# A change to a kernel

A Trainium2 kernel in raw Bass. Each change is traced through the code before it is run; then its result is given, and at the end why.

## The inputs

From the reference program:

~~~python
D_MODEL = 1024
BATCH = 1
SEQ = 2048
DEPTH = 1
D_G = D_MODEL // 4
N_GROUPS = 5
D_MIX = N_GROUPS * D_G
N_SUB = 4
HEAD_DIM = D_G // N_SUB
CONV_A = 3
CONV_D = 31
CHUNK = 128
POOL_WINDOWS = (2, 4, 8, 16)
MEM_LEN = 256
LN_EPS = 1e-5
DEEPNORM_ALPHA = (2.0 * DEPTH) ** 0.25
DEEPNORM_BETA = (8.0 * DEPTH) ** -0.25
SPLIT_SIZES = (D_G, D_G, D_G, D_G, D_G, D_G, D_G, D_G, D_G, D_MIX)
D_IN = sum(SPLIT_SIZES)
SPLIT_OFFSETS = tuple(int(o) for o in np.cumsum(SPLIT_SIZES)[:-1])
N_META = 16
GRID_W = 64
Q_BLOCK = 128
ROPE_THETA = 10000.0
MLA_HEADS = 4
Q_LORA = 256
KV_LORA = 128
NOPE_DIM = 128
ROPE_DIM = 64
V_DIM = 128
QK_DIM = NOPE_DIM + ROPE_DIM
GQA_HEADS = 4
GQA_KV_HEADS = 2
GQA_DIM = 128
AXIAL_HALF = GQA_DIM // 2
MLA_WIDTH = MLA_HEADS * V_DIM
GQA_WIDTH = GQA_HEADS * GQA_DIM
MIX_WIDTH = MLA_WIDTH + GQA_WIDTH
IN_SPLITS = (Q_LORA, KV_LORA, ROPE_DIM, GQA_HEADS * GQA_DIM, GQA_KV_HEADS * GQA_DIM, GQA_KV_HEADS * GQA_DIM)
IN_COLS = sum(IN_SPLITS)
def setup_inputs(seed=0):
    out = dict(first_inputs(seed))
    for name, value in second_inputs(seed + 1).items():
        if name != "x":
            out[name + "_2"] = value
    return out
def setup_inputs(seed=0):
    import zlib
    import numpy as np
    out = dict(_drawn_inputs(seed))
    spreads = {}
    factors = {'sg_ln_g': 5.808,
     'sg_ln_b': 6.113,
     'sg_b': 3.312,
     'pool_scale': 2.736,
     'cc_dw_b': 3.941,
     'cc_ln_g': 3.944,
     'cc_ln_b': 3.445,
     'g_q_gqa_2': 3.469,
     'g_k_gqa_2': 3.15,
     'b_router_2': 3.089,
     'b_gate_up_2': 8.0,
     'b_down_2': 6.446,
     'ln2_b_2': 2.85}
    for name, (base, spread) in spreads.items():
        noise = np.random.default_rng([zlib.crc32(name.encode()), seed]).standard_normal(out[name].shape)
        drawn = base * np.exp(spread * noise) if base else spread * noise
        out[name] = __import__('jax').numpy.asarray(drawn.astype(out[name].dtype))
    for name, factor in factors.items():
        out[name] = (out[name] * factor).astype(out[name].dtype)
    return out
~~~

## The kernel

This version passes the check below. Parts that the changes do not touch are left out, as marked.

~~~python
import itertools
from contextlib import ExitStack, nullcontext
import numpy as np
import concourse.bass as bass
from concourse import mybir
ALU = mybir.AluOpType
ACT = mybir.ActivationFunctionType
AX = mybir.AxisListType.X
F32 = mybir.dt.float32
F32R = mybir.dt.float32r
I32 = mybir.dt.int32
U32 = mybir.dt.uint32
S = 2048
# ... lines 14 to 17 left out
NE = 32
CAP = 2048
GT = 52
# ... lines 21 to 37 left out
        at, held = {}, {}
# ... lines 39 to 46 left out
        self.sem = since.sem if since else nc.alloc_semaphore(name)
# ... lines 48 to 55 left out
    def at(self, *name):
        return self.sem, self.value[name]
class Loads:
    def __init__(self, nc, name, since=None):
        self.sem = since.sem if since else nc.alloc_semaphore(name)
# ... lines 61 to 64 left out
    def at(self, n):
        return self.sem, self.base + 16 * n
class Gate:
    def __init__(self, nc):
        self.over = {e: nc.alloc_semaphore(f"over_{e}") for e in ("pe", "dve", "act", "pool", "sp")}
# ... lines 70 to 79 left out
    nc.sync.sem_inc(G.over["sp"], 1)
    for eng in (nc.tensor, nc.vector, nc.scalar, nc.gpsimd, nc.sync):
# ... lines 82 to 88 left out
def mixer_stage(nc, A, banks, yTd, ident, eps_ln, ctx):
    M = Stage()
    M.A, M.yTd, M.ident, M.eps = A, yTd, ident, eps_ln
    def sb(name, shape, dt=F32):
        return ctx.enter_context(nc.sbuf_tensor("m_" + name, shape, dt))
    M.raw = sb("raw", [128, 3, 2048])
    M.xh = sb("xh", [128, 2, 8, CH], F32R)
    M.xl = sb("xl", [128, 2, 8, CH], F32R)
    M.wh = sb("wh", [128, 2, 8, 256], F32R)
    M.wl = sb("wl", [128, 2, 8, 256], F32R)
# ... lines 99 to 138 left out
    def pair(*k):
        return [k + (0,), k + (1,)]
# ... lines 141 to 143 left out
    for c in range(4):
# ... lines 145 to 152 left out
        gt = pair("gt", c)
# ... lines 154 to 156 left out
        def lows(k):
            return [("lo",) + u + (i,) for u in units_behind(M, c, k) for i in range(2)]
# ... lines 159 to 186 left out
    at = M.place[M.groups[n]]
# ... lines 188 to 204 left out
    sp, A = nc.sync, M.A
# ... lines 206 to 240 left out
        b, _, before = bank[key]
# ... lines 242 to 288 left out
    def project(c, k, between=None):
# ... lines 290 to 368 left out
def mixer_act(nc, M):
    act, ps, v, a, A = nc.scalar, M.ps, M.v, M.a, M.A
# ... lines 371 to 380 left out
    def product(*key):
        act.wait_ge(*filled(M, key))
        return ps[M.bank[key][0]]
    def high(u):
        kind, c, k = u
        n = M.place[u]
        act.wait_ge(M.rawld[n % 3].sem, 16 * (n // 3 + 1))
        if kind == "x" and c >= 2:
            act.wait_ge(*filled(M, ("p", c - 2, 13, 1)))
        if kind == "w" and M.turn_of[u] >= 2:
            act.wait_ge(*filled(M, ("p",) + M.groups[M.turn_of[u] - 2][1:] + (1,)))
        for i, (r, hi, lo) in enumerate(split_halves(M, u)):
            act.copy(hi, r).then_inc(*a.step("hi", *u, i))
# ... lines 394 to 400 left out
    nb, sm = M.st[:, 4:8], M.st[:, 8:12]
    def weigh(c, m):
# ... lines 403 to 405 left out
        for h in range(4):
            p = ps[M.bank[("s", c, m, h % 2)][0]]
            t = act.activation(M.pe_[:, h, :], p[:, (h // 2) * 256:(h // 2 + 1) * 256], ACT.Exp,
                               bias=nb[:, h:h + 1], scale=0.125, accum_out=sm[:, h:h + 1])
# ... lines 410 to 422 left out
    def gate(c, k, behind):
# ... lines 424 to 434 left out
    for c in range(4):
# ... lines 436 to 496 left out
        for j in range(2):
            act.activation(M.acc[:, j, :], M.acc[:, j, :], ACT.Silu, bias=M.pc[:, PC_CLB + j:PC_CLB + j + 1],
                           scale=M.pc[:, PC_CLG + j:PC_CLG + j + 1]).then_inc(*a.step("silu", c, j))
# ... lines 500 to 520 left out
def mixer_dve(nc, M):
    dve, ps, v, a, g = nc.vector, M.ps, M.v, M.a, M.g
    st, pc = M.st, M.pc
    def product(*key):
        dve.wait_ge(*filled(M, key))
        return ps[M.bank[key][0]]
    def softmax(c, m):
        mx, nb, sm, rc = st[:, 0:4], st[:, 4:8], st[:, 8:12], st[:, 12:16]
# ... lines 529 to 532 left out
        dve.tensor_scalar(nb, mx, -0.125, None, ALU.mult).then_inc(*v.step("nb", c, m))
# ... lines 534 to 538 left out
    def window(c, j):
# ... lines 540 to 543 left out
        for i in range(2):
            lo = 64 * i
            src = (M.tmp2, M.tmp3)[j][:, i, :]
# ... lines 547 to 556 left out
    def low(u):
        for i, (r, hi, lo) in enumerate(split_halves(M, u)):
            dve.wait_ge(*a.at("hi", *u, i))
            dve.tensor_tensor(lo, r, hi.bitcast(F32), ALU.subtract).then_inc(*v.step("lo", *u, i))
    def lows(c, k):
        for u in units_behind(M, c, k):
            low(u)
    def gated(c, k):
        for j in range(2):
            y = 2 * (k - 9) + j
            dve.wait_ge(*a.at("p", c, k, j))
            if k == 9:
                dve.wait_ge(*v.at("p", c, 1, j))
            if k == 10:
                dve.wait_ge(*v.at("gu", c, j))
            dve.tensor_tensor(M.yT[:, y, :], M.yT[:, y, :], M.tmp2[:, j, 0:CH], ALU.mult).then_inc(*v.step("gated", c, k, j))
# ... lines 573 to 674 left out
def mixer_pool(nc, M):
# ... lines 676 to 680 left out
    def sums(c, j):
# ... lines 682 to 684 left out
        src, w = M.Ct[:, j, :], 1
        for i in range(2 if j == 0 else 4):
# ... lines 687 to 690 left out
            src = out
# ... lines 692 to 706 left out
def join_stage(nc, A, banks, yTd, h0d, w2r, eps_ln, since, ctx):
    J = Stage()
    J.A, J.yTd, J.h0d, J.w2r, J.eps = A, yTd, h0d, w2r, eps_ln
    def sb(name, shape, dt=F32):
        return ctx.enter_context(nc.sbuf_tensor("j_" + name, shape, dt))
# ... lines 712 to 722 left out
    first = [("y", i, q) for i in range(2) for q in range(2)] + [("wo", k) for k in range(10)]
# ... lines 724 to 726 left out
    for i in range(17):
        now, back = i < 16, i >= 1
        ahead = i + 2 < 16
# ... lines 730 to 748 left out
def join_sync(nc, J):
    sp, A = nc.sync, J.A
    def rows(i):
        if i >= 2:
            sp.wait_ge(*J.v.at("y", i - 2, 1))
        lo = i % 2 * 128
        sp.dma_start(J.yr[:, i % 2], J.yTd[i // 2, :, :, lo:lo + 128]).then_inc(*J.yld[i % 2].more())
# ... lines 756 to 786 left out
        b, _, before = J.bank[("out", i, n)]
# ... lines 788 to 814 left out
def join_act(nc, J):
# ... lines 816 to 819 left out
    def high(i):
        act.wait_ge(J.yld[i % 2].sem, 16 * (i // 2 + 1))
        if i >= 2:
            act.wait_ge(*filled(J, ("out", i - 2, 1)))
        for q in range(2):
            act.copy(J.yh[:, i % 2, 5 * q:5 * q + 5].rearrange("p a b -> p (a b)"),
                     J.yr[:, i % 2, 5 * q:5 * q + 5].rearrange("p a b -> p (a b)")).then_inc(*a.step("y", i, q))
# ... lines 827 to 843 left out
def join_dve(nc, J):
    dve, v, a, g = nc.vector, J.v, J.a, J.g
    def low(i):
        for q in range(2):
            dve.wait_ge(*a.at("y", i, q))
            dve.tensor_tensor(J.yl[:, i % 2, 5 * q:5 * q + 5].rearrange("p a b -> p (a b)"),
                              J.yr[:, i % 2, 5 * q:5 * q + 5].rearrange("p a b -> p (a b)"),
                              J.yh[:, i % 2, 5 * q:5 * q + 5].rearrange("p a b -> p (a b)").bitcast(F32), ALU.subtract).then_inc(*v.step("y", i, q))
# ... lines 852 to 887 left out
            dve.tensor_tensor(y, y, J.LN[:, 1, :], ALU.add).then_inc(*v.step("first", i - 1, 1))
# ... lines 889 to 896 left out
def join_pool(nc, J):
    pool, g, v = nc.gpsimd, J.g, J.v
    pool.wait_ge(J.lnld.sem, J.lnld.n)
    def scale(i, q, x):
# ... lines 901 to 905 left out
            pool.tensor_tensor(x, x, J.LN[0:n, 3, :], ALU.add).then_inc(*g.step("add", i, q))
# ... lines 907 to 917 left out
    P = Stage()
    P.A, P.h0d, P.qTd, P.kTd, P.vd, P.ident, P.eps = A, h0d, qTd, kTd, vd, ident, eps_rms
    def sb(name, shape, dt=F32):
        return ctx.enter_context(nc.sbuf_tensor("p_" + name, shape, dt))
    P.w2r, P.early = w2r, early
    P.w2h = sb("w2h", [128, 8, 1472], F32R)
    P.w2l = sb("w2l", [128, 8, 1472], F32R)
    P.wqb = sb("wqb", [128, 2, 768])
    P.wkvb = sb("wkvb", [128, 1024])
    P.pc = sb("pc", [128, 3])
    P.gg = sb("gg", [128, 2, 128])
    P.ht = sb("ht", [128, 2, 1024])
    P.hTh = sb("hTh", [128, 2, 8, 128], F32R)
    P.hTl = sb("hTl", [128, 2, 8, 128], F32R)
    P.qt = sb("qt", [128, 2, 10, 128], F32R)
    P.kt = sb("kt", [128, 2, 7, 128], F32R)
    P.st = sb("st", [128, 32])
    P.ra, P.rb = w2r[:, 0, 0:1024], w2r[:, 1, 0:1024]
    P.vt = w2r[:, 2, 0:768].rearrange("p (a b) -> p a b", a=6)
    P.sq, P.an = w2r[:, 3, 0:256], w2r[:, 4, 0:384]
    P.rp = w2r[:, 3, 256:1024].rearrange("p (a b) -> p a b", a=2)
    P.aT = w2r[:, 4, 384:768].rearrange("p (a b) -> p a b", a=3)
    P.ps, P.full = banks.ap, banks.full
    P.tiles = [(n, t, rows_of(t), t < 16) for n, t in enumerate(TILES)]
# ... lines 942 to 958 left out
    P.bank = banks.turns(z, (0, 1, 2, 3, 4)) | banks.turns(b, (5, 6, 7))
    P.a, P.v, P.g = Steps(nc, "", a, since.a), Steps(nc, "", v, since.v), Steps(nc, "", g, since.g)
    P.const = Loads(nc, "p_const")
    P.htld = [Loads(nc, f"p_ht{i}") for i in range(2)]
    P.rpld = [Loads(nc, f"p_rp{i}") for i in range(2)]
    P.vtst, P.ktst, P.qtst = Loads(nc, "p_vt"), Loads(nc, "p_kt"), Loads(nc, "p_qt")
# ... lines 965 to 970 left out
    sp, A = nc.sync, P.A
# ... lines 972 to 1008 left out
def project_pe(nc, P):
    pe, ps, v, a, g, ident = nc.tensor, P.ps, P.v, P.a, P.g, P.ident
    def opened(*key):
        b, _, before = P.bank[key]
# ... lines 1013 to 1020 left out
        for hf in range(2):
# ... lines 1022 to 1106 left out
    def product(*key):
        act.wait_ge(*filled(P, key))
        return ps[P.bank[key][0]]
# ... lines 1110 to 1113 left out
        for hf in range(2):
# ... lines 1115 to 1124 left out
        before = None
# ... lines 1126 to 1178 left out
def project_dve(nc, P):
# ... lines 1180 to 1182 left out
    def low(lo, src, hi):
        return dve.tensor_tensor(lo, src, hi.bitcast(F32), ALU.subtract)
    def turn(n):
# ... lines 1186 to 1188 left out
        for hf in range(2):
            ks = slice(4 * hf, 4 * hf + 4)
# ... lines 1191 to 1254 left out
    pool, g, v, A = nc.gpsimd, P.g, P.v, P.A
# ... lines 1256 to 1292 left out
            def sb(name, shape, dt=F32):
                return life.enter_context(nc.sbuf_tensor("a_" + name, shape, dt))
# ... lines 1295 to 1309 left out
        for to, h in ((self.K0, 0), (self.KR, 4)):
            sp.dma_start(to[:, :, 15 * 128:S].bitcast(F32), kTd[:, h, :, 15 * 128:S].rearrange("z p n -> p z n")).then_inc(*on.more())
def attend_stage(nc, A, banks, qTd, kTd, vd, od, ident, early, ctx):
    P = Stage()
    P.early = early
    P.qTd, P.kTd, P.vd, P.od, P.ident = qTd, kTd, vd, od, ident
    def sb(name, shape, dt=F32):
        return ctx.enter_context(nc.sbuf_tensor("a_" + name, shape, dt))
    sb("early", [128, 43136 // 4])
    P.K = [early.K0, sb("K1", [128, 2, L], F32R)]
    P.KR, P.V, P.oT, P.o, P.sc, P.rec = early.KR, early.V, early.oT, early.o, early.sc, early.rec
    P.Q = sb("Q", [128, 2, 2, S], F32R)
    P.QR = sb("QR", [128, 2, S], F32R)
    P.P = sb("P", [128, 2, L])
    P.PT = sb("PT", [128, 2, NT, 512])
    P.ps, P.full = banks.ap, banks.full
    P.steps = [(h, i) for h in range(8) for i in range(16)]
    N = len(P.steps)
    P.N = N
# ... lines 1329 to 1352 left out
    P.bank = banks.turns(s, (0, 1, 2, 3, 4)) | banks.turns(t, (5, 6)) | banks.turns(o, (7,))
    P.v, P.a = Steps(nc, "attend_vector", v), Steps(nc, "attend_scalar", a)
    P.kld, P.vld, P.qld, P.ost = ([Loads(nc, f"a_{n}{i}") for i in range(2)] for n in ("K", "V", "Q", "o"))
    P.first = Loads(nc, "a_first")
# ... lines 1357 to 1362 left out
    G, z = (m - 5) // 4, (m - 5) % 4
    return G, list(range(4 * z, 4 * z + 4)) + ([16] if z == 3 else [])
def attend_sync(nc, P):
    sp, qTd, kTd, vd = nc.sync, P.qTd, P.kTd, P.vd
# ... lines 1367 to 1401 left out
    for G in range(P.N // 4):
# ... lines 1403 to 1412 left out
def attend_pe(nc, P):
    pe, ps, v, a, ident = nc.tensor, P.ps, P.v, P.a, P.ident
    def opened(*key):
        b, _, before = P.bank[key]
# ... lines 1417 to 1419 left out
    def scores(m, c):
        h, i = P.steps[m]
        lo, w = SCW[c]
        qs = slice(i * 128, (i + 1) * 128)
# ... lines 1424 to 1469 left out
        G, tiles = value_tiles(m)
# ... lines 1471 to 1481 left out
def attend_act(nc, P):
    act, ps, v, a = nc.scalar, P.ps, P.v, P.a
    for m in range(P.N + 6):
# ... lines 1485 to 1492 left out
        if m < P.N:
            scale = SQK_M if P.steps[m][0] < 4 else SQK_G
# ... lines 1495 to 1509 left out
def attend_dve(nc, P):
    dve, ps, v, a = nc.vector, P.ps, P.v, P.a
    for m in range(P.N + 6):
# ... lines 1513 to 1544 left out
        if m >= 9 and m % 4 == 1 and m // 4 - 2 < P.N // 4:
# ... lines 1546 to 1551 left out
            dve.tensor_tensor(P.o[:, G % 2], p[:, :].rearrange("p (k d) -> p k d", k=4),
                              P.rec[:, G % 3, :].unsqueeze(2).to_broadcast([128, 4, 128]), ALU.mult).then_inc(*v.step("u", G))
class Route:
# ... lines 1555 to 1561 stand in the diff
    P.A, P.h0d, P.od, P.h1d, P.sumd, P.tabd, P.R, P.ident, P.eps_ln, P.eps_rms = A, h0d, od, h1d, sumd, tabd, R, ident, eps_ln, eps_rms
    def sb(name, shape, dt=F32):
        return ctx.enter_context(nc.sbuf_tensor("o_" + name, shape, dt))
    P.wor = sb("wor", [128, 2, 1024])
    P.woh = sb("woh", [128, 8, 1024], F32R)
    P.wol = sb("wol", [128, 8, 1024], F32R)
    P.wr = sb("wr", [128, 8, 32])
    P.go = sb("go", [128, 1024])
    P.LN = sb("LN", [128, 2, 1024])
    P.br = sb("br", [128, 32])
    P.erow = sb("erow", [128, 32])
    P.before = sb("before", [128, 128])
    P.ones = sb("ones", [128, 128])
    P.tokid = sb("tokid", [128, 16], I32)
    P.thr = sb("thr", [128, 15])
    P.zt = sb("zt", [128, NE * CAP // 128, 2], I32)
    P.zrow = sb("zrow", [128, 1024])
    P.pair = sb("pair", [128, 16, 4, 2], I32)
    P.slot = sb("slot", [128, 16, 4], U32)
    P.pos = sb("pos", [128, 16, 4])
    P.idf = sb("idf", [128, 16, 4])
    P.ob = sb("ob", [128, 3, 1024])
    P.hb = sb("hb", [128, 3, 1024])
    P.h1 = sb("h1", [128, 3, 1024])
    P.oTh = sb("oTh", [128, 2, 8, 128], F32R)
    P.oTl = sb("oTl", [128, 2, 8, 128], F32R)
    P.hT = sb("hT", [128, 2, 8, 128])
    P.sq = sb("sq", [128, 512])
    P.st = sb("st", [128, 2, 8])
    P.sl_ = sb("sl", [128, 16])
    P.lg = sb("lg", [128, 2, 32])
# ... lines 1593 to 1596 left out
    P.pr = sb("pr", [128, 4, 32])
    P.M = sb("M", [128, 2, 32])
    P.Macc = sb("Macc", [128, 32])
# ... lines 1600 to 1606 stand in the diff
    P.stage = [P.wor[:, 0], P.wor[:, 1], P.h1[:, 0], P.h1[:, 1], P.h1[:, 2]]
    b = [("to", 0, 0), ("to", 0, 1)]
    a = [("wo", k) for k in range(8)]
# ... lines 1610 to 1616 left out
    for i in range(18):
# ... lines 1618 to 1629 left out
        v += [("to", i + 1, 0), ("to", i + 1, 1)] if nxt else []
        v += [("pj", i, 1), ("st0", i), ("st1", i), ("ag", i), ("rs", i), ("ts", i)] if now else []
        v += [("rms", i + 2), ("o", i + 2, 0), ("o", i + 2, 1)] if i + 2 < 16 else []
        v += [("C", i - 2), ("Macc", i - 2), ("pr", i - 2), ("pos", i - 2), ("sf", i - 2), ("slot", i - 2)] if far else []
# ... lines 1634 to 1640 stand in the diff
    P.wold = [Loads(nc, f"o_wo{i}") for i in range(5)]
    P.obld, P.hbld, P.h1st = ([Loads(nc, f"o_{n}{i}") for i in range(3)] for n in ("ob", "hb", "h1"))
    return P
def route_sync(nc, P):
    sp, A, v = nc.sync, P.A, P.v
    def load(i):
        if i >= 3:
            sp.wait_ge(*filled(P, ("to", i - 3, 1)))
# ... lines 1649 to 1662 left out
    for i in range(16):
        if i + 2 < 16:
            load(i + 2)
        if i == 4:
            for c in range(2):
                sp.dma_start(P.R.raw[:, c].rearrange("p k n -> p (k n)"), A["wgu"][0, c]).then_inc(P.R.raw_full[c], 16)
# ... lines 1669 to 1673 left out
def route_pe(nc, P):
    pe, ps, v, a, g, ident = nc.tensor, P.ps, P.v, P.a, P.g, P.ident
# ... lines 1676 to 1727 left out
        if 1 <= i < 17:
            router(i - 1)
    p, f = opened("cnt")
# ... lines 1731 to 1738 stand in the diff
        act.wait_ge(*filled(P, key))
        return ps[P.bank[key][0]]
    def norms(i):
# ... lines 1742 to 1750 left out
        act.activation(z[:, 2:4], z[:, 0:2], ACT.Sqrt, bias=P.eps_rms[:], scale=1.0 / 512).then_inc(*a.step("sd", i))
    def turn_o(i):
        for hf in range(2):
# ... lines 1754 to 1756 left out
            act.copy(P.oTh[:, i % 2, 4 * hf:4 * hf + 4, :].rearrange("p a b -> p (a b)"), p[:, :]).then_inc(*a.step("toh", i, hf))
    for k in range(8):
        act.wait_ge(P.wold[k % 5].sem, 16 * (k // 5 + 1))
        act.copy(P.woh[:, k, :], P.stage[k % 5]).then_inc(*a.step("wo", k))
# ... lines 1761 to 1781 left out
def route_dve(nc, P):
    dve, ps, v, a, g, R = nc.vector, P.ps, P.v, P.a, P.g, P.R
    def product(*key):
        dve.wait_ge(*filled(P, key))
        return ps[P.bank[key][0]]
    def link(ins, *name):
        ins.then_inc(*v.step(*name))
        dve.wait_ge(*v.at(*name))
# ... lines 1790 to 1810 left out
    def turn_o(i):
        for hf in range(2):
            ks = slice(4 * hf, 4 * hf + 4)
# ... lines 1814 to 1863 left out
    for i in range(18):
# ... lines 1865 to 1872 left out
            norms(i + 2)
        if i >= 2:
            place(i - 2)
# ... lines 1876 to 1882 stand in the diff
    then(dve.tensor_copy(cnt[:, 0, :], p[:, 0:32]))
    then(dve.tensor_tensor(P.tb[:], cnt[:, 0, :].unsqueeze(2).to_broadcast([128, 32, 15]),
                           P.thr[:].unsqueeze(1).to_broadcast([128, 32, 15]), ALU.is_gt))
    then(dve.tensor_reduce(cnt[:, 1, :], P.tb[:], AX, ALU.add))
    then(dve.tensor_scalar(cnt[:, 1, :], cnt[:, 1, :], 1.0, None, ALU.add))
    nb, inc, exc, grp, ginc, gexc = (cnt[:, j, :] for j in range(1, 7))
# ... lines 1889 to 1891 left out
    then(dve.tensor_scalar(grp, grp, 1.0, None, ALU.add))
    then(dve.tensor_tensor_scan(ginc, ones[:, 0:32], grp, 0.0, ALU.mult, ALU.add))
    then(dve.tensor_tensor(gexc, ginc, grp, ALU.subtract))
    then(dve.tensor_copy(R.ngr, cnt[0:1, 5, 31:32]))
    oh8, sel = cnt[:, 7, :], cnt[:, 8, :]
# ... lines 1897 to 1916 stand in the diff
    pool.dma_start(P.LN[:, 0, :], bcast(A["ln1_g_2"], 1024)).then_inc(*P.const.more())
    pool.dma_start(P.LN[:, 1, :], bcast(A["ln1_b_2"], 1024)).then_inc(*P.const.more())
    pool.dma_start(P.br[:], bcast(A["b_router_2"], 32)).then_inc(*P.const.more())
    pool.dma_start(P.erow[:], A["erow"]).then_inc(*P.const.more())
# ... lines 1921 to 1926 left out
    for i in range(18):
# ... lines 1928 to 1933 left out
        if i >= 2:
# ... lines 1935 to 1937 left out
            for k in range(4):
                pool.indirect_dma_start(out=P.tabd, out_offset=bass.IndirectOffsetOnAxis(ap=P.slot[:, i - 2, k:k + 1], axis=0),
                                        in_=P.pair[:, i - 2, k, :], in_offset=None).then_inc(*P.scat.more())
    pool.wait_ge(P.scat.sem, P.scat.n)
def experts_stage(nc, A, banks, h1d, sumd, tabd, R, ident, ctx):
    E = Stage()
    E.A, E.h1d, E.sumd, E.tabd, E.R, E.ident = A, h1d, sumd, tabd, R, ident
    def sb(name, shape, dt=F32):
        return ctx.enter_context(nc.sbuf_tensor("e_" + name, shape, dt))
    def sem(name):
        return nc.alloc_semaphore("e_" + name)
    def sems(name, n):
        return [sem(f"{name}{i}") for i in range(n)]
    E.G, E.T = banks.ap[0:5], banks.ap[5:8]
# ... lines 1952 to 1969 stand in the diff
    E.hi_full = sem("hi_full")
    E.w_full, E.w_free = sem("w_full"), sem("w_free")
    E.bg_full, E.bg_free = sem("bg_full"), sem("bg_free")
    E.bd_full, E.bd_free = sem("bd_full"), sem("bd_free")
    E.idx_full = sem("idx_full")
    E.rows_in = sems("rows_in", 4)
# ... lines 1976 to 1985 stand in the diff
    return E
def take(eng, s, n=1):
    eng.wait_ge(s, n)
# ... lines 1989 to 1996 stand in the diff
def groups(E, eng):
# ... lines 1998 to 2027 stand in the diff
            d = (c + 2) % 6
            src = A["wgu"][bass.ds(e if c < 2 else en, 1), d] if d < 4 else A["wdn"][bass.ds(e, 1), d - 4]
            weights(d, src.rearrange("o p n -> p (o n)"))
    take(sp, E.raw_full[1], 16)
def experts_pool(nc, E):
# ... lines 2033 to 2035 left out
    def gather(r, b):
        with pool.If(r > b):
            take(pool, E.hx_free[b % 3])
            pool.indirect_dma_start(out=E.hx[:, b % 3, :], out_offset=None, in_=E.h1d,
                                    in_offset=bass.IndirectOffsetOnAxis(ap=E.idx[:, b, 0:1], axis=0)).then_inc(E.rows_in[b], 16)
            pool.reg_mov(fetched[b], pool.snap(fetched[b], min_val=0, max_val=16 * GT) + 16)
    def gathered(r, b):
        with pool.If(r > b):
            pool.wait_ge(E.rows_in[b], pool.snap(fetched[b], min_val=16, max_val=16 * GT))
            pool.sem_inc(E.hx_full[b % 3], 1)
    def add(r, blk, b):
        with pool.If(r > b):
# ... lines 2048 to 2051 left out
            pool.sem_inc(E.out_free[b], 1)
# ... lines 2053 to 2057 left out
    with pool.Fori(0, pool.value_load(E.R.ngr, min_val=1, max_val=GT - 4) + 2) as q:
# ... lines 2059 to 2071 left out
        with pool.If(r1 > 0):
            pool.dma_start(E.own[:], places(row1), allow_slow_non_contiguous=True).then_inc(E.own_in, 16)
            pool.wait_ge(E.own_in, q * 16)
            pool.sem_inc(E.own_full, 1)
        gather(r, 3)
        gathered(r, 3)
        for n, value in zip(names, (r, row, blk, r1, blk1)):
            pool.reg_mov(kept[n], value)
def experts_pe(nc, E):
    pe, ident = nc.tensor, E.ident
# ... lines 2082 to 2150 stand in the diff
        t = act.activation(y, y, ACT.Copy, scale=E.own[:, b, 1:2].bitcast(F32))
# ... lines 2152 to 2230 stand in the diff
        if c == 4:
            take(dve, E.out_free[b])
# ... lines 2233 to 2273 stand in the diff
    for b in range(4):
        with dve.If(left > b):
            outcome(5, b)
def norm_stage(nc, A, sumd, out, eps, since, ctx):
    C = Stage()
    C.A, C.sumd, C.out, C.eps = A, sumd, out, eps
    def sb(name, shape, dt=F32):
        return ctx.enter_context(nc.sbuf_tensor("c_" + name, shape, dt))
# ... lines 2282 to 2331 left out
def norm_dve(nc, C):
    dve, v, a = nc.vector, C.v, C.a
    def link(ins, *name):
        ins.then_inc(*v.step(*name))
        dve.wait_ge(*v.at(*name))
# ... lines 2337 to 2362 left out
def build(nc, A, out):
    ident = nc.alloc_sbuf_tensor("ident", [128, 128], F32)
# ... lines 2365 to 2367 left out
    h0d = nc.dram_tensor("h0d", (L, D), F32).ap()
# ... lines 2369 to 2372 left out
    od = nc.dram_tensor("od", (S, D), F32).ap()
    h1d = nc.dram_tensor("h1d", (S + 128, D), F32).ap()
    sumd = nc.dram_tensor("sumd", (S + 128, D), F32).ap()
    tabd = nc.dram_tensor("tabd", (NE * CAP, 2), I32).ap()
# ... lines 2377 to 2420 left out
    R = Route(nc)
    with ExitStack() as ctx:
        T = route_stage(nc, A, banks, h0d, od, h1d, sumd, tabd, R, ident, eps_ln, eps_rms, P, ctx)
# ... lines 2424 to 2489 left out
def shape_constants():
# ... lines 2491 to 2514 left out
    R = np.concatenate([c1, c1, -s1, s1, cr, cr, cc, cc, -sr, sr, -sc, sc], axis=1)
# ... lines 2516 to 2537 left out
~~~

## The check

Each version is built for the chip and then run in the instruction-level simulator with its race detector on. The run must end, and the outputs must be finite and agree with the reference within bounds. A version can fail by a data race, a semaphore race, a deadlock, NaN or inf, wrong values, a read of memory that it has not written, or a refusal by the build. The simulator fills memory that was never written with NaN and refuses most reads of bytes that still belong to an earlier tile.

## Change 1, to the kernel above

~~~diff
--- before.py
+++ after.py
@@ -1555,7 +1555,7 @@
     def __init__(self, nc):
         self.raw = nc.alloc_sbuf_tensor("r_raw", [128, 2, 8, 512], F32)
         self.raw_full = [nc.alloc_semaphore(f"r_raw_full{i}") for i in range(2)]
-        self.tab = nc.alloc_sbuf_tensor("r_tab", [4, GT + 1], I32)
+        self.tab = nc.alloc_sbuf_tensor("r_tab", [5, GT + 1], I32)
         self.ngr = self.tab[0:1, GT:GT + 1]
 def route_stage(nc, A, banks, h0d, od, h1d, sumd, tabd, R, ident, eps_ln, eps_rms, since, ctx):
     P = Stage()
@@ -1600,7 +1600,7 @@
     P.C = sb("C", [128, 32])
     P.sf = sb("sf", [128, 4])
     P.cnt = sb("cnt", [128, 9, 32])
-    P.gt = sb("gt", [128, 12])
+    P.gt = sb("gt", [128, 13])
     P.qcol = sb("qcol", [128, 1])
     P.tb = sb("tb", [128, 32, 15])
     P.ps, P.full = banks.ap, banks.full
@@ -1634,7 +1634,7 @@
         v += [(n, i - 1) for n in ("lg", "m8", "i8", "idf", "ex", "neg", "oh", "M", "rec", "gate")] if back else []
         g += [("mul", i), ("add", i)] if now else []
     b += [("cnt",), ("tab",)]
-    v += [("end", k) for k in range(30)]
+    v += [("end", k) for k in range(34)]
     P.bank = banks.turns(b, tuple(range(8)))
     P.a, P.v, P.g = Steps(nc, "", a, since.a), Steps(nc, "", v, since.v), Steps(nc, "", g, since.g)
     P.const, P.tab0, P.scat = (Loads(nc, "o_" + n) for n in ("const", "zt", "scatter"))
@@ -1731,8 +1731,8 @@
     pe.wait_ge(*v.at("Macc", 15))
     pe.matmul(p[:, 0:32], P.ones[:], P.Macc[:], start=True, stop=True).then_inc(f, 1)
     p, f = opened("tab")
-    pe.wait_ge(*v.at("end", 28))
-    pe.transpose(p[0:4, 0:128], P.gt[:, 8:12], ident[:]).then_inc(f, 1)
+    pe.wait_ge(*v.at("end", 32))
+    pe.transpose(p[0:5, 0:128], P.gt[:, 8:13], ident[:]).then_inc(f, 1)
 def route_act(nc, P):
     act, ps, v, a = nc.scalar, P.ps, P.v, P.a
     def product(*key):
@@ -1876,7 +1876,7 @@
         if 1 <= i < 17:
             choose(i - 1)
     cnt, gt, ones = P.cnt, P.gt, P.ones
-    n = iter(range(30))
+    n = iter(range(34))
     def then(ins):
         link(ins, "end", next(n))
     p = product("cnt")
@@ -1897,20 +1897,22 @@
     then(dve.tensor_scalar(oh8, gexc, P.qcol[:, 0:1], None, ALU.is_le))
     then(dve.tensor_scalar(sel, ginc, P.qcol[:, 0:1], None, ALU.is_le))
     then(dve.tensor_tensor(oh8, oh8, sel, ALU.subtract))
-    for j, src in enumerate((P.erow[:], nb, gexc, exc)):
+    for j, src in enumerate((P.erow[:], nb, gexc, exc, cnt[:, 0, :])):
         then(dve.tensor_tensor(sel, oh8, src, ALU.mult))
         then(dve.tensor_reduce(gt[:, j:j + 1], sel, AX, ALU.add))
-    e_, n_, gx, bx, s_ = (gt[:, j:j + 1] for j in range(5))
-    o_ = gt[:, 8:12]
+    e_, n_, gx, bx, all_, s_ = (gt[:, j:j + 1] for j in range(6))
+    o_ = gt[:, 8:13]
     then(dve.tensor_tensor(s_, P.qcol[:], gx, ALU.subtract))
     then(dve.tensor_copy(o_[:, 0:1], e_))
     then(dve.scalar_tensor_tensor(out=o_[:, 1:2], in0=s_, scalar=-4.0, in1=n_, op0=ALU.mult, op1=ALU.add))
     then(dve.tensor_scalar(o_[:, 1:2], o_[:, 1:2], 4.0, 0.0, ALU.min, ALU.max))
-    then(dve.tensor_scalar(gt[:, 5:6], s_, 512.0, None, ALU.mult))
-    then(dve.scalar_tensor_tensor(out=o_[:, 2:3], in0=e_, scalar=float(CAP), in1=gt[:, 5:6], op0=ALU.mult, op1=ALU.add))
+    then(dve.tensor_scalar(gt[:, 6:7], s_, 512.0, None, ALU.mult))
+    then(dve.scalar_tensor_tensor(out=o_[:, 2:3], in0=e_, scalar=float(CAP), in1=gt[:, 6:7], op0=ALU.mult, op1=ALU.add))
     then(dve.scalar_tensor_tensor(out=o_[:, 3:4], in0=s_, scalar=4.0, in1=bx, op0=ALU.mult, op1=ALU.add))
+    then(dve.scalar_tensor_tensor(out=o_[:, 4:5], in0=s_, scalar=-512.0, in1=all_, op0=ALU.mult, op1=ALU.add))
+    then(dve.tensor_scalar(o_[:, 4:5], o_[:, 4:5], 512.0, 0.0, ALU.min, ALU.max))
     p = product("tab")
-    then(dve.tensor_copy(R.tab[:, 0:GT], p[0:4, 0:GT]))
+    then(dve.tensor_copy(R.tab[:, 0:GT], p[0:5, 0:GT]))
 def route_pool(nc, P):
     pool, A, v, g, R = nc.gpsimd, P.A, P.v, P.g, P.R
     pool.dma_start(P.go[:], bcast(A["g_o"], 1024)).then_inc(*P.const.more())
@@ -1952,18 +1954,18 @@
     E.raw = R.raw
     E.wh = sb("wh", [128, 2, 8, 512], F32R)
     E.wl = sb("wl", [128, 2, 8, 512], F32R)
-    E.bg = sb("bg", [128, 2048])
+    E.bg = sb("bg", [16, 128])
+    E.bgT = sb("bgT", [128, 16])
+    E.one = sb("one", [128, 16])
     E.bd = sb("bd", [128, 1024])
     E.idx = sb("idx", [128, 4, 2], I32)
     E.own = sb("own", [128, 4, 2], I32)
     E.hx = sb("hx", [128, 3, 1024])
-    E.hTh = sb("hTh", [128, 4, 8, 128], F32R)
-    E.hTl = sb("hTl", [128, 4, 8, 128], F32R)
-    E.aTh = sb("aTh", [128, 4, 8, 128], F32R)
-    E.aTl = sb("aTl", [128, 4, 8, 128], F32R)
-    E.tt = sb("tt", [128, 512])
-    E.gg = sb("gg", [128, 256])
-    E.act = sb("act", [128, 4, 256])
+    E.hT = sb("hT", [128, 2, 8, 512], F32R)
+    E.aTh = sb("aTh", [128, 8, 512], F32R)
+    E.aTl = sb("aTl", [128, 8, 512], F32R)
+    E.gate = sb("gate", [128, 512])
+    E.up = sb("up", [128, 2, 512])
     E.Y = sb("Y", [128, 4, 1024])
     E.junk = sb("junk", [128, 8])
     E.raw_full, E.raw_free = R.raw_full, sems("raw_free", 2)
@@ -1976,10 +1978,10 @@
     E.hx_full, E.hx_free = sems("hx_full", 3), sems("hx_free", 3)
     E.t_full, E.t_hi, E.t_free = sems("t_full", 3), sems("t_hi", 3), sems("t_free", 3)
     E.hT_full = sems("hT_full", 4)
-    E.aT_full = sems("aT_full", 4)
+    E.aT_full, E.bias_full = sem("aT_full"), sem("bias_full")
     E.g_full, E.g_free = sems("g_full", 5), sems("g_free", 5)
-    E.glu, E.sig = sem("glu"), sem("sig")
-    E.act_full = sems("act_full", 4)
+    E.bias_in, E.l_in = sem("bias_in"), sem("l_in")
+    E.glu, E.sig, E.a_full, E.a_hi = sem("glu"), sem("sig"), sem("a_full"), sem("a_hi")
     E.out_full, E.y_full, E.out_free = sems("out_full", 4), sems("y_full", 4), sems("out_free", 4)
     E.own_in, E.own_full, E.summed = sem("own_in"), sem("own_full"), sem("summed")
     E.dv, E.warmed = sem("dv"), sem("warmed")
@@ -1989,8 +1991,19 @@
     eng.sem_inc(s, -n)
 def product_bank(c, b):
     return b if b or c % 2 == 0 else 4
-def rows_bank(b, hf, bulk):
-    return (2 * b + hf) % 3 if bulk else b % 2 if hf else 2
+def rows_bank(b, hf):
+    return (2 * b + hf) % 3
+WIDTHS = range(128, 513, 32)
+BOTH = 224
+def by_width(eng, m, program, widths=WIDTHS):
+    if len(widths) == 1:
+        program(widths[0])
+        return
+    n = len(widths) // 2
+    with eng.If(m <= widths[n - 1]):
+        by_width(eng, m, program, widths[:n])
+    with eng.If(m > widths[n - 1]):
+        by_width(eng, m, program, widths[n:])
 def present(eng, r, b):
     return eng.If(r > b) if b else nullcontext()
 SWIGLU_ALPHA = 1.702
@@ -1998,30 +2011,33 @@
     return eng.Fori(0, eng.value_load(E.R.ngr, min_val=1, max_val=GT - 1))
 def entry(E, eng, row, q, lo, hi):
     return eng.value_load(E.R.tab[row:row + 1, bass.ds(q, 1)], min_val=lo, max_val=hi)
-def between(eng, c, b, r, rn, acts, rows, k):
-    if k == (0 if c == 4 else 2 if b else 4) and 1 <= c <= 4:
-        acts(c - 1, b)
+def between(eng, c, b, r, rn, bias, rows, k):
     if k in (2, 6) and c == 4:
         with eng.If(rn > b):
-            rows(b, k // 4, rows_bank(b, k // 4, False))
+            rows(b, k // 4)
+    if k == 4 and c == 5 and b == 0:
+        bias()
     if k == 6 and c == 5 and b == 0:
         for j in range(1, 4):
             with eng.If(r <= j):
                 with eng.If(rn > j):
-                    rows(j, 0, rows_bank(j, 0, True))
-                    rows(j, 1, rows_bank(j, 1, True))
+                    rows(j, 0)
+                    rows(j, 1)
 def experts_sync(nc, E):
     sp, A = nc.sync, E.A
     def weights(c, src):
         take(sp, E.raw_free[c % 2])
         sp.dma_start(E.raw[:, c % 2].rearrange("p k n -> p (k n)"), src).then_inc(E.raw_full[c % 2], 16)
+    def bias(e):
+        sp.dma_start(E.bg[:], A["bgu"][bass.ds(e, 1), :].rearrange("o (t p) -> (o t) p", p=128)).then_inc(E.bg_full, 16)
+    bias(entry(E, sp, 0, 0, 0, NE - 1))
     with groups(E, sp) as q:
         e = entry(E, sp, 0, q, 0, NE - 1)
         en = entry(E, sp, 0, q + 1, 0, NE - 1)
         for c in range(6):
             if c == 0:
                 take(sp, E.bg_free)
-                sp.dma_start(E.bg[:], A["bgu"][bass.ds(e, 1), :].broadcast_to([128, 2048])).then_inc(E.bg_full, 16)
+                bias(en)
             if c == 2:
                 take(sp, E.bd_free)
                 sp.dma_start(E.bd[:], A["bdn"][bass.ds(e, 1), :].broadcast_to([128, 1024])).then_inc(E.bd_full, 16)
@@ -2082,69 +2098,112 @@
     for s in E.hx_free:
         pe.sem_inc(s, 1)
     pe.sem_inc(E.w_free, 1)
-    def rows(b, hf, t):
+    def rows(b, hf):
+        t = rows_bank(b, hf)
         if hf == 0:
             take(pe, E.hx_full[b % 3])
         take(pe, E.t_free[t])
         for k in range(4):
             x = pe.transpose(E.T[t][:, k * 128:(k + 1) * 128], E.hx[:, b % 3, (4 * hf + k) * 128:(4 * hf + k + 1) * 128], ident[:])
         x.then_inc(E.t_full[t], 1)
-    def acts(c, b):
-        take(pe, E.act_full[b])
-        take(pe, E.t_free[b % 2])
-        for k in range(2):
-            t = pe.transpose(E.T[b % 2][:, k * 128:(k + 1) * 128], E.act[:, b, k * 128:(k + 1) * 128], ident[:])
-        t.then_inc(E.t_full[b % 2], 1)
-    def product(c, b, r, rn):
-        xh, xl = (E.hTh, E.hTl) if c < 4 else (E.aTh, E.aTl)
+    def bias():
+        take(pe, E.bg_full, 16)
+        take(pe, E.t_free[2])
+        pe.transpose(E.T[2][:, 0:16], E.bg[:, :], ident[0:16, 0:16]).then_inc(E.bias_full, 1)
+    def gate_up(v):
+        for c, j, z in itertools.product(range(4), range(2), range(2)):
+            g = 2 * j + z
+            first = j == z == 0
+            take(pe, E.g_free[g])
+            if c == 0 and first:
+                for b in range((v + 127) // 128):
+                    take(pe, E.hT_full[b])
+            f = slice(256 * z + 128 * j, 256 * z + 128 * j + 128)
+            both = E.G[g][:, :].rearrange("p (y n) -> p y n", y=2)[:, :, 0:min(v, 256)]
+            for k in range(8):
+                if first and k % 2 == 0:
+                    take(pe, E.w_full)
+                wh, wl = E.wh[:, c % 2, k, f], E.wl[:, c % 2, k, f]
+                if v <= BOTH:
+                    t = pe.matmul(both, wh, E.hT[:, :, k, 0:v], start=(k == 0), stop=False)
+                else:
+                    t = pe.matmul(E.G[g][:, 0:v], wh, E.hT[:, 0, k, 0:v], start=(k == 0), stop=False)
+                if first and k == 0:
+                    t.then_inc(E.w_free, 1)
+                if v > BOTH:
+                    pe.matmul(E.G[g][:, 0:v], wh, E.hT[:, 1, k, 0:v], start=False, stop=False)
+                t = pe.matmul(E.G[g][:, 0:v], wl, E.hT[:, 0, k, 0:v], start=False, stop=(k == 7))
+            t.then_inc(E.g_full[g], 1)
+    def down(c, b, r, rn):
         g = product_bank(c, b)
         take(pe, E.g_free[g])
-        if c == 4:
-            take(pe, E.aT_full[b])
         n = 0
         for k in range(8):
             if b == 0 and k % 2 == 0:
                 take(pe, E.w_full)
-            between(pe, c, b, r, rn, acts, rows, k)
-            if k == 6 and c == 4:
-                take(pe, E.aT_full[b])
-            for x, y in ((xh, E.wh), (xh, E.wl), (xl, E.wh)):
-                t = pe.matmul(E.G[g][:, :], x[:, b, k, :], y[:, c % 2, k, :], start=(n == 0), stop=(n == 23))
+            if b == 0 and c == 4 and k in (0, 6, 7):
+                take(pe, E.aT_full)
+            between(pe, c, b, r, rn, bias, rows, k)
+            for x, y in ((E.aTh, E.wh), (E.aTh, E.wl), (E.aTl, E.wh)):
+                t = pe.matmul(E.G[g][:, :], x[:, k, b * 128:(b + 1) * 128], y[:, c % 2, k, :], start=(n == 0), stop=(n == 23))
                 if n == 0 and b == 0:
                     t.then_inc(E.w_free, 1)
                 n += 1
         t.then_inc(E.g_full[g], 1)
     first = entry(E, pe, 1, 0, 1, 4)
+    bias()
     for b in range(4):
         with present(pe, first, b):
-            rows(b, 0, rows_bank(b, 0, True))
-            rows(b, 1, rows_bank(b, 1, True))
+            rows(b, 0)
+            rows(b, 1)
     with groups(E, pe) as q:
         r = entry(E, pe, 1, q, 1, 4)
         rn = entry(E, pe, 1, q + 1, 0, 4)
-        for c in range(6):
+        by_width(pe, entry(E, pe, 4, q, 0, 512), gate_up)
+        for c in (4, 5):
             for b in range(4):
                 with present(pe, r, b):
-                    if c == 0:
-                        take(pe, E.hT_full[b])
-                    product(c, b, r, rn)
+                    down(c, b, r, rn)
 def experts_act(nc, E):
     act = nc.scalar
     act.wait_ge(E.warmed, 1)
-    def acts(c, b):
-        take(act, E.t_full[b % 2])
-        act.copy(E.aTh[:, b, 2 * c:2 * c + 2, :].rearrange("p a b -> p (a b)"), E.T[b % 2][:, 0:256]).then_inc(E.t_hi[b % 2], 1)
-    def rows(b, hf, t):
+    def rows(b, hf):
+        t = rows_bank(b, hf)
         take(act, E.t_full[t])
-        act.copy(E.hTh[:, b, 4 * hf:4 * hf + 4, :].rearrange("p a b -> p (a b)"), E.T[t][:, :]).then_inc(E.t_hi[t], 1)
-    def high(n, c, r, rn):
-        take(act, E.raw_full[n % 2], 16)
-        take(act, E.w_free)
-        for i in range(4):
-            if c >= 0:
-                between(act, c, 0, r, rn, acts, rows, 2 * i)
-            act.copy(E.wh[:, n % 2, 2 * i:2 * i + 2, :].rearrange("p k n -> p (k n)"),
-                     E.raw[:, n % 2, 2 * i:2 * i + 2, :].rearrange("p k n -> p (k n)")).then_inc(E.hi_full, 1)
+        act.copy(E.hT[:, 0, 4 * hf:4 * hf + 4, b * 128:(b + 1) * 128],
+                 E.T[t][:, :].rearrange("p (k n) -> p k n", k=4)).then_inc(E.t_hi[t], 1)
+    def bias():
+        pass
+    def high(n, i):
+        if i == 0:
+            take(act, E.raw_full[n % 2], 16)
+            take(act, E.w_free)
+        act.copy(E.wh[:, n % 2, 2 * i:2 * i + 2, :].rearrange("p k n -> p (k n)"),
+                 E.raw[:, n % 2, 2 * i:2 * i + 2, :].rearrange("p k n -> p (k n)")).then_inc(E.hi_full, 1)
+    def pair(c, j, v, n, quarters):
+        y = E.up[:, j, 0:v]
+        if v <= BOTH:
+            for z, to in ((0, E.gate[:, 0:v]), (1, y)):
+                take(act, E.g_full[2 * j + z])
+                act.activation(to, E.G[2 * j + z][:, 256:256 + v], ACT.Identity,
+                               bias=E.bgT[:, 4 * c + 2 * z + j:4 * c + 2 * z + j + 1], scale=1.0).then_inc(E.l_in, 1)
+        high(n, quarters[0])
+        take(act, E.glu)
+        act.activation(E.gate[:, 0:v], E.gate[:, 0:v], ACT.Silu, scale=SWIGLU_ALPHA).then_inc(E.sig, 1)
+        for i in quarters[1:]:
+            high(n, i)
+        take(act, E.a_full)
+        act.copy(E.aTh[:, 2 * c + j, 0:v], y).then_inc(E.a_hi, 1)
+    def gate_up(v):
+        for c in range(5):
+            if c:
+                pair(c - 1, 1, v, c + 1, (0, 1))
+            else:
+                high(c + 1, 0)
+                high(c + 1, 1)
+            if c < 4:
+                high(c + 1, 2)
+                pair(c, 0, v, c + 1, (3,))
     def scale(c, b):
         take(act, E.out_full[b])
         y = E.Y[:, b, (c - 4) * 512:(c - 3) * 512]
@@ -2152,79 +2211,107 @@
         if c == 5:
             t.then_inc(E.y_full[b], 1)
     first = entry(E, act, 1, 0, 1, 4)
-    high(0, -1, None, None)
+    for i in range(4):
+        high(0, i)
     for b in range(4):
         with present(act, first, b):
-            rows(b, 0, rows_bank(b, 0, True))
-            rows(b, 1, rows_bank(b, 1, True))
+            rows(b, 0)
+            rows(b, 1)
     with groups(E, act) as q:
         act.activation(E.junk[0:1, 7:8], E.junk[0:1, 6:7], ACT.Silu)
-        high(1, 0, None, None)
         r = entry(E, act, 1, q, 1, 4)
         rn = entry(E, act, 1, q + 1, 0, 4)
-        for c in range(6):
+        take(act, E.bias_in)
+        by_width(act, entry(E, act, 4, q, 0, 512), gate_up)
+        for c in (4, 5):
             if c == 5:
                 take(act, E.own_full)
                 for b in range(4):
                     with present(act, r, b):
                         scale(4, b)
-            if c:
-                high((c + 1) % 6, c, r, rn)
+            for i in range(4):
+                between(act, c, 0, r, rn, bias, rows, 2 * i)
+                if c == 5 or i >= 2:
+                    high((c + 1) % 6, i)
             for b in range(4):
                 with present(act, r, b):
                     if b > 0:
-                        for k in (0, 2, 6):
-                            between(act, c, b, r, rn, acts, rows, k)
-                    if c < 4:
-                        take(act, E.glu)
-                        act.activation(E.gg[:], E.gg[:], ACT.Silu, scale=SWIGLU_ALPHA).then_inc(E.sig, 1)
+                        for k in (2, 6):
+                            between(act, c, b, r, rn, bias, rows, k)
                     if c == 5:
                         scale(5, b)
 def experts_dve(nc, E):
     dve, junk = nc.vector, E.junk
-    for s in E.g_free + E.t_free + E.out_free + [E.bg_free]:
+    for s in E.g_free + E.t_free + E.out_free:
         dve.sem_inc(s, 1)
     dve.memset(junk[0:1, 6:7], 0.0).then_inc(E.warmed, 1)
     def link(ins):
         ins.then_inc(E.dv, 1)
         take(dve, E.dv)
-    cell = {s: i for i, s in enumerate(E.raw_free + E.aT_full + E.hT_full + E.hx_free + E.g_free + [E.bg_free, E.bd_free])}
+    cell = {s: i for i, s in enumerate(E.raw_free + E.hT_full + E.hx_free + E.g_free + [E.bg_free, E.bd_free])}
     def over(s):
         p, k = 32 * (cell[s] % 4), cell[s] // 4
         dve.memset(junk[p:p + 1, k:k + 1], 0.0).then_inc(s, 1)
     def low(lo, src, hi):
         return dve.tensor_tensor(lo, src, hi.bitcast(F32), ALU.subtract)
-    def acts(c, b):
-        take(dve, E.t_hi[b % 2])
-        low(E.aTl[:, b, 2 * c:2 * c + 2, :].rearrange("p a b -> p (a b)"), E.T[b % 2][:, 0:256],
-            E.aTh[:, b, 2 * c:2 * c + 2, :].rearrange("p a b -> p (a b)")).then_inc(E.t_free[b % 2], 1)
-        if c >= 2:
-            over(E.aT_full[b])
-    def rows(b, hf, t):
+    def rows(b, hf):
+        t = rows_bank(b, hf)
         take(dve, E.t_hi[t])
-        low(E.hTl[:, b, 4 * hf:4 * hf + 4, :].rearrange("p a b -> p (a b)"), E.T[t][:, :],
-            E.hTh[:, b, 4 * hf:4 * hf + 4, :].rearrange("p a b -> p (a b)")).then_inc(E.t_free[t], 1)
+        ks, qs = slice(4 * hf, 4 * hf + 4), slice(b * 128, (b + 1) * 128)
+        low(E.hT[:, 1, ks, qs], E.T[t][:, :].rearrange("p (k n) -> p k n", k=4), E.hT[:, 0, ks, qs]).then_inc(E.t_free[t], 1)
         if hf:
             over(E.hT_full[b])
             over(E.hx_free[b % 3])
-    def lows(n, c, r, rn):
-        for i in range(4):
-            if c >= 0:
-                between(dve, c, 0, r, rn, acts, rows, 2 * i)
-            take(dve, E.hi_full)
-            low(E.wl[:, n % 2, 2 * i:2 * i + 2, :].rearrange("p k n -> p (k n)"),
-                E.raw[:, n % 2, 2 * i:2 * i + 2, :].rearrange("p k n -> p (k n)"),
-                E.wh[:, n % 2, 2 * i:2 * i + 2, :].rearrange("p k n -> p (k n)")).then_inc(E.w_full, 1)
-        over(E.raw_free[n % 2])
-    def gated(c, b):
-        g = product_bank(c, b)
-        take(dve, E.g_full[g])
-        link(dve.tensor_tensor(E.tt[:], E.G[g][:, :], E.bg[:, c * 512:(c + 1) * 512], ALU.add))
-        dve.sem_inc(E.g_free[g], 1)
-        dve.tensor_scalar(E.gg[:], E.tt[:, 0:256], 7.0, None, ALU.min).then_inc(E.glu, 1)
-        link(dve.tensor_scalar(E.act[:, b, :], E.tt[:, 256:512], 7.0, -7.0, ALU.min, ALU.max))
+    def bias():
+        take(dve, E.bias_full)
+        link(dve.tensor_tensor(E.bgT[:], E.T[2][:, 0:16], E.one[:], ALU.add))
+        dve.sem_inc(E.t_free[2], 1)
+        dve.sem_inc(E.bg_free, 1)
+        dve.sem_inc(E.bias_in, 1)
+    def lows(n, i):
+        take(dve, E.hi_full)
+        low(E.wl[:, n % 2, 2 * i:2 * i + 2, :].rearrange("p k n -> p (k n)"),
+            E.raw[:, n % 2, 2 * i:2 * i + 2, :].rearrange("p k n -> p (k n)"),
+            E.wh[:, n % 2, 2 * i:2 * i + 2, :].rearrange("p k n -> p (k n)")).then_inc(E.w_full, 1)
+        if i == 3:
+            over(E.raw_free[n % 2])
+    def pair(c, j, v, n, quarters):
+        p, q = E.G[2 * j], E.G[2 * j + 1]
+        bg, bu = E.bgT[:, 4 * c + j:4 * c + j + 1], E.bgT[:, 4 * c + 2 + j:4 * c + 3 + j]
+        x, y = E.gate[:, 0:v], E.up[:, j, 0:v]
+        if v <= BOTH:
+            for part, b in ((x, p), (y, q)):
+                take(dve, E.l_in)
+                dve.tensor_tensor(part, part, b[:, 0:v], ALU.add).then_inc(E.dv, 1)
+            take(dve, E.dv, 2)
+            dve.tensor_scalar(x, x, 7.0, None, ALU.min).then_inc(E.glu, 1)
+            link(dve.tensor_scalar(y, y, 8.0, None, ALU.min))
+        else:
+            take(dve, E.g_full[2 * j])
+            dve.tensor_scalar(x, p[:, 0:v], bg, 7.0, ALU.add, ALU.min).then_inc(E.glu, 1)
+            take(dve, E.g_full[2 * j + 1])
+            link(dve.tensor_scalar(y, q[:, 0:v], bu, 8.0, ALU.add, ALU.min))
+        dve.sem_inc(E.g_free[2 * j], 1)
+        dve.sem_inc(E.g_free[2 * j + 1], 1)
+        lows(n, quarters[0])
         take(dve, E.sig)
-        dve.scalar_tensor_tensor(out=E.act[:, b, :], in0=E.act[:, b, :], scalar=1.0, in1=E.gg[:], op0=ALU.add, op1=ALU.mult).then_inc(E.act_full[b], 1)
+        dve.scalar_tensor_tensor(out=y, in0=y, scalar=-6.0, in1=x, op0=ALU.max, op1=ALU.mult).then_inc(E.a_full, 1)
+        for i in quarters[1:]:
+            lows(n, i)
+        take(dve, E.a_hi)
+        t = low(E.aTl[:, 2 * c + j, 0:v], y, E.aTh[:, 2 * c + j, 0:v])
+        if 2 * c + j >= 5:
+            t.then_inc(E.aT_full, 1)
+    def gate_up(v):
+        for c in range(5):
+            if c:
+                pair(c - 1, 1, v, c + 1, (0, 1))
+            else:
+                lows(c + 1, 0)
+                lows(c + 1, 1)
+            if c < 4:
+                lows(c + 1, 2)
+                pair(c, 0, v, c + 1, (3,))
     def outcome(c, b):
         g = product_bank(c, b)
         take(dve, E.g_full[g])
@@ -2233,41 +2320,48 @@
         dve.scalar_tensor_tensor(out=E.Y[:, b, (c - 4) * 512:(c - 3) * 512], in0=E.G[g][:, :], scalar=1.0 / SWIGLU_ALPHA, in1=E.bd[:, (c - 4) * 512:(c - 3) * 512],
                                  op0=ALU.mult, op1=ALU.add).then_inc(E.out_full[b], 1)
         over(E.g_free[g])
-    was, ahead = dve.alloc_register("e_was"), dve.alloc_register("e_ahead")
+    was, ahead, wide = dve.alloc_register("e_was"), dve.alloc_register("e_ahead"), dve.alloc_register("e_wide")
     dve.reg_mov(was, 0)
     first = entry(E, dve, 1, 0, 1, 4)
     dve.reg_mov(ahead, first)
-    lows(0, -1, None, None)
+    dve.reg_mov(wide, entry(E, dve, 4, 0, 0, 512))
+    dve.memset(E.one[:], 0.0).then_inc(E.dv, 1)
+    take(dve, E.dv)
+    for c in range(4):
+        dve.memset(E.one[:, 4 * c + 2:4 * c + 4], 1.0).then_inc(E.dv, 1)
+    take(dve, E.dv, 4)
+    link(dve.memset(E.gate[:], 0.0))
+    for x in (E.aTh, E.aTl):
+        link(dve.tensor_copy(x[:], E.gate[:].unsqueeze(1).to_broadcast([128, 8, 512])))
+    for i in range(4):
+        lows(0, i)
+    bias()
     for b in range(4):
         with present(dve, first, b):
-            rows(b, 0, rows_bank(b, 0, True))
-            rows(b, 1, rows_bank(b, 1, True))
+            rows(b, 0)
+            rows(b, 1)
     with groups(E, dve) as q:
         left, r = dve.snap(was, min_val=0, max_val=4), dve.snap(ahead, min_val=1, max_val=4)
         for b in range(4):
             with dve.If(left > b):
                 outcome(5, b)
         over(E.bd_free)
-        lows(1, 0, None, None)
+        by_width(dve, dve.snap(wide, min_val=0, max_val=512), gate_up)
         rn = entry(E, dve, 1, q + 1, 0, 4)
-        for c in range(6):
-            if c == 0:
-                take(dve, E.bg_full, 16)
+        dve.reg_mov(wide, entry(E, dve, 4, q + 1, 0, 512))
+        for c in (4, 5):
             if c == 4:
                 take(dve, E.bd_full, 16)
-            if c:
-                lows((c + 1) % 6, c, r, rn)
-            for b in range(4 if c < 5 else 0):
+            for i in range(4):
+                between(dve, c, 0, r, rn, bias, rows, 2 * i)
+                if c == 5 or i >= 2:
+                    lows((c + 1) % 6, i)
+            for b in range(4 if c == 4 else 0):
                 with present(dve, r, b):
                     if b > 0:
-                        for k in (0, 2, 6):
-                            between(dve, c, b, r, rn, acts, rows, k)
-                    if c < 4:
-                        gated(c, b)
-                    else:
-                        outcome(c, b)
-            if c == 3:
-                over(E.bg_free)
+                        for k in (2, 6):
+                            between(dve, c, b, r, rn, bias, rows, k)
+                    outcome(c, b)
         dve.reg_mov(was, r)
         dve.reg_mov(ahead, rn)
     left = dve.snap(was, min_val=0, max_val=4)
~~~

### Trace

1. The hunks, in order.
 - Route tables: `r_tab` 4 to 5 partitions, `gt` 12 to 13 columns, 30 to 34 "end" steps, the wait moved from 28 to 32, `p[0:5, 0:128]`, and a new row 4 holding tokens per group.
 - Experts buffers: `bg` [16,128], new `bgT`, `one`, `hT`, `gate`, `up`; `aTh`/`aTl` reshaped; `tt`, `gg`, `act` dropped.
 - Semaphores: `aT_full` becomes single; `bias_full`, `bias_in`, `l_in`, `a_full`, `a_hi` are added; `act_full` goes.
 - `by_width`, `between` and `rows_bank` change.
 - sync: a bias load in the prologue, then one per group for the next expert.
 - PE: `bias`, `gate_up`, `down`. ACT and DVE: `pair`, `high`/`lows` by quarter, zero fill of `aTh`/`aTl`.

2. Step count. The fifth source adds two `then` calls and `o_[:, 4:5]` adds two, so 30 becomes 34. The tab copy is index 33 and the last write of `o_` is 32, which PE awaits. Columns: sums 0 to 4, `s_` 5, temporary 6, `o_` 8 to 12. Nothing overlaps.

3. Does row 4 agree with row 1? For 513 tokens, s=1 gives 513-512=1, clamped to 1. The block count is one plus the thresholds exceeded; the values of `thr` are in left-out lines, but 15 of them for CAP 2048 fit steps of 128. For m=129 the width is 160 and `(160+127)//128` is 2; m=128 gives 1; m=0 takes 128 and 1 block, and every group has r at least 1. A padding column has zero `oh8`, so 0. On that reading, the `hT_full` takes match the rows produced.

4. Layout. `f = 256*z + 128*j` picks gate or up, half j, of chunk c. Bias element t*128+p lands in `bgT[p, t]`, with gate t=4c+j and up t=4c+2+j, as both engines index. `one` is 1.0 at 4c+2 and 4c+3, so up carries +1 and the clamp -7..7 becomes -6..8. Output goes to `aTh[:, 2*c+j]`, the former k index. The `1.0 / SWIGLU_ALPHA` in `outcome` still matches.

5. The narrow product. For v=224, `both` covers columns 0..223 and 256..479 of one bank, 448 of 512. `start` at k=0 clears the bank's bits and writes both parts; later wl matmuls add on 0..v-1. The Trainium skill's PSUM page says that a matmul without the first flag adds where the bit is set, which holds here. The 256 half never sees `stop=True`; that page says the last flag has no effect on hardware. ACT reads 256..256+v only after `g_full`.

6. Do ACT and DVE collide on a bank? ACT reads G[2j], increments `l_in`, then reads G[2j+1]. DVE takes one `l_in` before touching G[2j] and the second before G[2j+1]. So each bank passes from one engine to the other. PE returns only after `g_free`, which follows `take(dve, E.dv, 2)` and a `link`. In the wide branch the linked second operation covers the first, VectorE being a strict FIFO.

7. Is `up[:, 0]` overwritten by ACT while DVE still forms `aTl` of the previous chunk? Between them ACT takes the `glu` of pair(c-1,1), which DVE issues after that subtraction. For `up[:, 1]` the `glu` of pair(c,0) serves. `gate` is read by the multiply that signals `a_full`, and ACT takes it before its next write. Same-engine chains on DVE: x and y pass `take(dve, E.dv, 2)`, y passes `link`, and the multiply's y passes through `a_full` and `a_hi`. All closed.

8. Weight turns. Quarters: chunk 1 is 0,1,2 then (3,); chunks 2 to 4 are (0,1), 2, (3,); chunk 5 is (0,1), then 2 and 3 at c=4; chunk 0 has four at c=5. ACT and DVE agree. PE takes `w_full` four times per chunk, and `w_free` comes once per chunk.

9. Deadlock at the seam? `high(5,0)` in pair(3,1) needs PE's first matmul of chunk 4. That needs `aT_full` once (index 5, pair(2,1)), `g_free[0]` (pair(3,0)) and `lows(4,0)`: all earlier on both queues. PE's k=6 takes index 6, and k=7 index 7 from pair(3,1), which needs only `high(5,0)` and `high(5,1)`. Three increments, three takes. In pair, DVE's `lows` follows `glu` while ACT's `high` precedes its take of `glu`, and the second quarter precedes ACT's take of `a_full`. No cycle.

10. Bias turns. The prologue load raises `bg_full` by 16; PE transposes into T[2]; DVE forms `bgT` and raises `t_free[2]`, `bg_free`, `bias_in`. sync then loads the next bias at c=0, and PE uses it at c=5, k=4. DVE rewrites `bgT` at c=5, i=2, after it has consumed every `l_in`, so ACT's reads are done. The removed initial increment of `bg_free` is replaced by the prologue's. One leftover `bias_in` and load at the end hurt nothing in the printed lines.

11. Row turns. At c=4, b=0, ACT and DVE call rows at i=1 and i=3, PE at k=2 and k=6; b above 0 uses 2 and 6 on all three; c=5, k=6 handles new blocks. T[2] alternates in the same order on PE and DVE. `hT` is rewritten only after a transpose that follows all `gate_up` matmuls; the TensorE page states that matmuls complete in program order.

12. Never-written reads? `down` reads all 128 columns of a block though only v were written. `tensor_copy` of the zeroed `gate` fills `aTh` and `aTl` before the loop, linked; later tails hold finite older values on padding rows. `hT` columns up to v lie in present blocks. `one` is set and awaited before `bias`.

13. Operands and space. `ident[0:16, 0:16]` fits the 16-partition input; each DVE operation has at most one PSUM input; the DMA source merges to 16 rows of 128. Experts space falls by about 8 KB, and route grows by 4 bytes. `over` has 16 cells, columns 0 to 3, clear of 6 and 7.

14. Forecast. The riskiest new access is ACT reading the 256 half of G and DVE the lower half of the same bank; `take(dve, E.l_in)` closes it. No fault was found; the open points are the unstopped half, and how the builder handles the nested branches. A pass is expected.

Verdict before the run: it passes the check (chance of passing: 82 in 100).

### Result

The version passed the check. It also gave the right result on a Trainium2 chip.

## Why change 1 passed

A near version failed with a data race:

~~~text
RaceCondition: Single-core race (core 0)
WRITE(e_bg) without proper synchronization with prior op READ(e_bg) which is PE instruction #12559, but this WRITE is only synchronized with PE instructions through #12558. The current op is SDMA packets on HWDGE queue of SP (qSPDynamicHW) engines 0,1,2,3,4,5,6,7,8,9,10,11,12,13,14,15 (#443 on engine 0).
Prior Instruction I-28836 :  PE Matmult out=[dt.float32@ps7_set:[[512, 128], [1, 16]]] in=[dt.float32@ident_set:[[128, 16], [1, 16]], dt.float32@e_bg_set:[[128, 16], [1, 128]]] start_tensor_calc=True stop_tensor_calc=True is_transpose=True tile_size=(32, 128) tile_position=(0, 0)  update:S[e_bias_full]++1
[cut]
~~~

From that version to this one:

~~~diff
--- before.py
+++ after.py
@@ -2243,5 +2243,5 @@
 def experts_dve(nc, E):
     dve, junk = nc.vector, E.junk
-    for s in E.g_free + E.t_free + E.out_free + [E.bg_free]:
+    for s in E.g_free + E.t_free + E.out_free:
         dve.sem_inc(s, 1)
     dve.memset(junk[0:1, 6:7], 0.0).then_inc(E.warmed, 1)
~~~

The place most exposed is the single buffer `E.bg`, now reloaded one expert ahead. sync loads it before the loop without any take, and in every group does `take(sp, E.bg_free)` and then `bias(en)`. The rule, from the code, is that each reload must wait until PE's transpose has read the previous load.

Only DVE's `bias()` now raises `bg_free`. It does so after `take(dve, E.bias_full)`, which that transpose increments. With the initial count at zero, the first take needs the prologue transpose finished, and each later take needs the transpose of the previous load. Before the change the prologue load did not exist, so an initial credit was right.

The near version keeps `[E.bg_free]` in the initial increments. That one extra credit lets sync run a turn early: the write of `E.bg` can go out while the preceding load's transpose is unordered with it. The message names exactly this: a WRITE of `e_bg` on SP's queue against PE #12559, a transpose of `e_bg` into `ps7` (`E.T[2]`) that updates `e_bias_full`, with the write synchronized only through #12558. Which turn it was is not printed; the prologue transpose is likely. The near version on a chip: not run.

The trace in hindsight. Step 10 decided it: it matches the removed credit to the prologue's and checks that the reload follows the transpose. One phrase there is loose: "One leftover `bias_in` and load". For N groups there are N+1 loads and N+1 transposes, so the last load is still transposed, though no group uses it; what remains on the semaphores is one `bias_in` and one `bg_free` (N+1 raised, N taken each). The space and step counts recompute: 80896 to 72320 bytes per partition over the experts buffers that change, and 30 to 34. Step 3 rests on the left-out `thr`, as it says. The pass settles the doubts in step 14 for the simulator, the unstopped half and the nested branches; the chip result is reported as right as well.

To carry over. When a change adds a prologue load, issued without any take, ahead of a loop guarded by a free-count semaphore, check that the semaphore's initial credit for that buffer is dropped, since the prologue has already spent the empty buffer.
